# A change to a kernel

A Trainium2 kernel in Tile. Each change is traced through the code before it is run; then its result is given, and at the end why.

## The inputs

From the reference program:

~~~python
D_MODEL = 1024
BATCH = 1
SEQ = 512
DEPTH = 1
HEAD_DIM = 64
N_ATTN_HEADS = 8
ATTN_WIDTH = N_ATTN_HEADS * HEAD_DIM
N_SGU_GROUPS = 8
SGU_GROUP_DIM = 64
SGU_WIDTH = N_SGU_GROUPS * SGU_GROUP_DIM
MIX_WIDTH = ATTN_WIDTH + SGU_WIDTH
IN_WIDTH = 3 * ATTN_WIDTH + 2 * SGU_WIDTH
DILATION_PATTERNS = ((128, 1), (512, 4), (2048, 16))
SGU_CHUNK = 128
ROPE_THETA = 500000.0
ROT_DIM = HEAD_DIM // 4
N_GROUPS = 4
EXPERTS_PER_GROUP = 8
TOP_K = 2
EXPERT_FF = 256
LN_EPS = 1e-5
NEG_INF = -1e30
DEEPNORM_ALPHA = (2 * DEPTH) ** 0.25
DEEPNORM_BETA = (8 * DEPTH) ** -0.25
DEPTH_2 = 2
GRID_W = 64
NA_HEADS = D_MODEL // (4 * HEAD_DIM)
NA_WIN_H = 8
NA_WIN_W = 16
MLA_HEADS = 3 * D_MODEL // (8 * HEAD_DIM)
MLA_Q_LORA = D_MODEL // 4
MLA_KV_LORA = D_MODEL // 8
MLA_NOPE = 64
MLA_ROPE = 32
MLA_V = 64
MLA_BLOCK = 128
SWA_HEADS = 3 * D_MODEL // (8 * HEAD_DIM)
SWA_KV_HEADS = 2
SWA_WINDOW = 128
SWA_BLOCK = 128
ROPE_THETA_2 = 10000.0
N_EXPERTS = 16
EC_CAPACITY = 2
def setup_inputs(seed=0):
    out = dict(first_inputs(seed))
    for name, value in second_inputs(seed + 1).items():
        if name != "x":
            out[name + "_2"] = value
    return out
def setup_inputs(seed=0):
    import zlib
    import numpy as np
    out = dict(_drawn_inputs(seed))
    spreads = {}
    factors = {'sgu_ln_b': 6.145,
     'b_group': 6.335,
     'b_expert': 6.827,
     'mla_q_norm_2': 3.256,
     'swa_sink_2': 8.0}
    for name, (base, spread) in spreads.items():
        noise = np.random.default_rng([zlib.crc32(name.encode()), seed]).standard_normal(out[name].shape)
        drawn = base * np.exp(spread * noise) if base else spread * noise
        out[name] = __import__('jax').numpy.asarray(drawn.astype(out[name].dtype))
    for name, factor in factors.items():
        out[name] = (out[name] * factor).astype(out[name].dtype)
    return out
~~~

## The kernel

This version passes the check below. Parts that the changes do not touch are left out, as marked.

~~~python
import math
import numpy as np
import concourse.bacc as _bacc
import concourse.bass as bass
import concourse.tile as _tile
from concourse import mybir
from concourse.bass_utils import run_bass_kernel_spmd as _run
import concourse._compat as _compat
def _quiet(msg, *args, **kwargs):
    kwargs.pop("level", None)
_compat.warn_once_per_call_stack = _quiet
_compat.log.warn_once_per_call_stack = _quiet
# ... lines 13 to 16 left out
F = mybir.dt.float32
R = mybir.dt.float32r
# ... lines 19 to 22 left out
OP = mybir.AluOpType
AX = mybir.AxisListType
P = 128
NT = 4
D = 1024
NEG = -1e30
# ... lines 29 to 35 stand in the diff
PI_A = 6.28125
PI_B = 0.0019350051879882812
PI_C = float(np.float32(TWO_PI - PI_A - PI_B))
MAGIC = 12582912.0
# ... lines 40 to 52 left out
def _constants():
    c = {}
    i = np.arange(P)
    eye = np.eye(P, dtype=np.float32)
    x = np.arange(512)
    d = i[:, None] + 384 - x[None, :]
    mult = (d <= 128).astype(int) + (d % 4 == 0) + (d % 16 == 0)
    with np.errstate(divide="ignore"):
        mix = np.where((d >= 0) & (mult > 0), -np.log(np.maximum(mult, 1e-30)), -NEG).astype(np.float32)
# ... lines 62 to 71 stand in the diff
    parts = [("eye", eye), ("ones", ones), ("before", before), ("tok", tok), ("num", num), ("mix", mix), ("tril", tril),
             ("inv1", inv1), ("iota", iota), ("band", band)]
    for name, dim in (("64", 64), ("32", 32)):
        inv = (1.0 / (np.float32(10000.0) ** (np.arange(0, dim, 2, dtype=np.float32) / np.float32(dim)))).astype(np.float32)
        ang = (np.arange(512, dtype=np.float32)[:, None] * inv[None, :]).astype(np.float32)
        for f, g in (("cos", np.cos), ("sin", np.sin)):
            t = g(ang.astype(np.float64)).astype(np.float32).reshape(NT, P, dim // 2).transpose(1, 0, 2)
            parts.append((f + name, t.reshape(P, -1)))
        if dim == 32:
            both = ang.T[np.r_[0:16, 0:16]].astype(np.float64)
            turn = np.concatenate([np.ones((64, 512)), np.cos(both), np.sin(both) * np.repeat([[-1.0], [1.0]], 16, 0)])
            parts.append(("turn", (turn * -(96.0 ** -0.5)).astype(np.float32)))
    at = 0
    for name, a in parts:
        c[name] = (at, a.shape[1])
        at += a.shape[1]
    return c, np.ascontiguousarray(np.concatenate([a for _, a in parts], 1), dtype=np.float32)
CONST, CONST_ARRAY = _constants()
NA_TILES = [[(0, 128, 0)], [(192, 128, 128)], [(384, 128, 256)], [(128, 64, 0), (320, 64, 256)]]
def _window_bias(rpb):
    out = np.full((rpb.shape[0], P, 4, 4, 256), NEG, rpb.dtype)
    for i, pieces in enumerate(NA_TILES):
        at = 0
        for q0, n, k0 in pieces:
            q, k = np.arange(q0, q0 + n), np.arange(k0, k0 + 256)
# ... lines 97 to 100 left out
            out[:, at:at + n, :, i] = np.where(inside, rpb[:, :, dr, dc], rpb.dtype.type(NEG)).transpose(0, 2, 1, 3)
            at += n
    return out
def _layout(inp):
    a = {k: np.asarray(v) for k, v in inp.items()}
    out = {}
    def rows(w, per):
        return w.reshape(w.shape[0] // P, P, -1) if per is None else w
# ... lines 109 to 158 left out
class Rows:
    def __init__(self, tiles):
        self.tiles = tiles
    def __getitem__(self, at):
        p, t, *rest = at
        return self.tiles[t // 2][(p, t % 2, *rest)]
class Kernel:
# ... lines 166 to 169 left out
    def copy(self, out, in_, eng=None):
        nc = self.nc
        if eng is None:
# ... lines 173 to 180 left out
    def constants(self, pool, first, last, eng=None, bufs=None):
        a, (b, n) = CONST[first][0], CONST[last]
        t = pool.tile([P, b + n - a], F, name="cst", **({} if bufs is None else {"bufs": bufs}))
        (eng or self.nc.gpsimd).dma_start(t, self.I["const"][:, a:b + n])
        for name, (at, n) in CONST.items():
            if a <= at <= b:
                setattr(self, name, t[:, at - a:at - a + n])
    def quarter(self, i, shape, name):
        return self.wide.tile(shape, R, name=name, tag=f"w{i}")
# ... lines 190 to 192 left out
    def half(self, i, kind, n, side=None):
        return self.places.tile([P, n, 2048 // n], kind, name="half", tag=f"{side or self.free}{i}")
    def rows(self, side):
        return Rows([self.half(i, F, 2, side) for i in range(2)])
    def bcast_row(self, dst, name, lead=None, eng=None):
        src = self.I[name]
        if lead is not None:
# ... lines 200 to 202 left out
    def rsqrt(self, y, x, scale, eps):
# ... lines 204 to 207 left out
        nc.vector.tensor_scalar(a, x, scale, eps, op0=OP.mult, op1=OP.add)
        nc.vector.tensor_scalar(y.bitcast(I32), a.bitcast(I32), 1, None, op0=OP.logical_shift_right)
        nc.vector.tensor_scalar(y.bitcast(I32), y.bitcast(I32), -1.0, 1597463007.0, op0=OP.mult, op1=OP.add)
        nc.vector.tensor_scalar(a, a, -0.5, None, op0=OP.mult)
        for _ in range(3):
            nc.vector.tensor_tensor(t, y, y, OP.mult)
            nc.vector.tensor_tensor(t, t, a, OP.mult)
            nc.vector.scalar_tensor_tensor(y, t, 1.5, y, op0=OP.add, op1=OP.mult)
# ... lines 216 to 221 left out
    def unit(self, src, shape):
        k = self.ring_at
        self.ring_at += 1
        if k in self.once:
            t = self.once[k]()
        else:
            pool, tag = self.ring[(k - sum(x < k for x in self.once)) % len(self.ring)]
# ... lines 229 to 233 left out
    def split(self, pool, w, tag, bufs=None, scale=None):
        nc = self.nc
        kw = {} if bufs is None else {"bufs": bufs}
        t = pool.tile([P, 2] + list(w.shape[1:]), R, name=tag, tag=tag, **kw)
# ... lines 238 to 240 left out
    def transpose_split(self, src, hi, lo, gain=None, bias=None, tmp=None):
        nc = self.nc
        for j in range(8):
# ... lines 244 to 246 left out
            if gain is None:
                nc.scalar.activation(hi(j), ps, AF.Copy)
                nc.vector.tensor_tensor(lo(j), ps, hi(j), OP.subtract)
            elif bias is None:
# ... lines 251 to 253 left out
            else:
                g, b = gain[:, j:j + 1], bias[:, j:j + 1]
                x = tmp[0].tile([P, 512], F, name="p", tag="p", bufs=tmp[1])
                nc.vector.tensor_scalar(x, ps, g, b, op0=OP.mult, op1=OP.add)
                nc.scalar.activation(hi(j), x, AF.Copy)
                nc.vector.tensor_tensor(lo(j), x, hi(j), OP.subtract)
    def project(self, ws_pool, xT, unit, width, evac, tag="A"):
        acc = [self.psum.tile([P, 2, 256], F, name="acc", tag=tag, bufs=2 if tag == "A" else self.nS)
               for _ in range(2)]
        for jj in range(4):
            ws = self.split(ws_pool, unit[:, 2 * jj:2 * jj + 2, :], "ws")
            for j in range(2):
                k = 2 * jj + j
                for t in range(NT):
                    self.mm3(acc[t // 2][:, t % 2, :width],
                             (xT[0](k)[:, t * P:(t + 1) * P], xT[1](k)[:, t * P:(t + 1) * P]),
                             (ws[:, 0, j], ws[:, 1, j]),
# ... lines 271 to 275 left out
        ps = self.psum.tile([P, 512], F, name="pT", tag="T", bufs=2)
# ... lines 277 to 284 left out
        ps = self.psum.tile([P, 512], F, name="pT", tag="T", bufs=2)
        for t in range(NT):
            nc.tensor.transpose(ps[:, t * P:(t + 1) * P], src(t), self.eye)
        ps = order(ps)
        nc.scalar.activation(k1, ps, AF.Copy)
        nc.vector.tensor_tensor(k2, ps, k1, OP.subtract)
    def soft(self, work, pairs, keys, mask=None, sink=None, neg=True, pieces=((0, P, 0),)):
# ... lines 292 to 300 left out
        if mask is None:
            nc.vector.tensor_reduce(st[:, 0:1], s[:, :n], axis=AX.X, op=OP.min)
            src = s[:, :n]
        else:
            for a, b, k0 in pieces:
                nc.vector.tensor_tensor_reduce(p[a:b, :n], s[a:b, k0:k0 + n], mask[a:b], 1.0,
                                               (3e38 if neg else -3e38) if sink is None else sink[1],
                                               OP.add, OP.min if neg else OP.max, st[a:b, 0:1])
# ... lines 309 to 313 left out
        if sink is not None:
            nc.scalar.activation(st[:, 2:3], st[:, 0:1], AF.Exp, bias=sink[0])
            nc.vector.tensor_tensor(st[:, 1:2], st[:, 1:2], st[:, 2:3], OP.add)
# ... lines 317 to 325 left out
    def pv(self, o, pts, vs, at=0, m=P):
        n = len(vs[0])
        for b in range(n):
            for s in range(2):
                self.nc.tensor.matmul(o[64 * s:64 * s + 64], vs[s][b], pts[s][:, b * P + at:b * P + at + m],
                                      start=(b == 0), stop=(b == n - 1))
    def slots_of(self, pool, sel, n):
        nc = self.nc
        ps = self.psum.tile([P, 512], F, name="pS", tag="S", bufs=self.nS)
        for t in range(NT):
            for u in range(t + 1):
                nc.tensor.matmul(ps[:, t * n:(t + 1) * n], self.ones_b if u < t else self.before_b, sel[:, u],
                                 start=(u == 0), stop=(u == t))
        return ps[:, :NT * n].rearrange("p (t e) -> p t e", t=NT)
    def combine(self, pool, y, tok, h, by_half=False, old=None, bufs=1, both=False):
        nc = self.nc
# ... lines 342 to 348 stand in the diff
            order.sort(key=lambda x: x[1])
        for at, (t, n) in enumerate(order):
            tag = "OS"[at % 2] if both else "O"
            ps = self.psum.tile([P, 512], F, name="pO", tag=tag, bufs=self.nO)
            k = 0
            for q in range(len(ds)):
                for i in range(2):
                    nc.tensor.matmul(ps, ds[q][:, t * P:(t + 1) * P], y[q][i][:, n * 512:(n + 1) * 512],
                                     start=(k == 0), stop=(k == 2 * len(ds) - 1))
                    k += 1
            hs = h[:, t, n * 512:(n + 1) * 512]
            nc.vector.tensor_tensor(hs, ps, (old or h)[:, t, n * 512:(n + 1) * 512], OP.add)
# ... lines 361 to 364 left out
    def run(self, out, stop=None):
        nc, tc, I = self.nc, self.tc, self.I
        self.once, self.ring_at = {}, 0
        from contextlib import ExitStack
        with ExitStack() as es:
            perm = es.enter_context(tc.tile_pool(name="perm", bufs=1))
            self.places = es.enter_context(tc.tile_pool(name="places", bufs=1, reuse_waits="tile"))
# ... lines 372 to 374 left out
            self.mid = es.enter_context(tc.tile_pool(name="mid", bufs=2, reuse_waits="tile"))
# ... lines 376 to 379 left out
            self.h, self.free = h, _ = self.rows("a"), "b"
            self.constants(perm, "eye", "num", nc.scalar)
            for t in range(NT):
# ... lines 383 to 389 stand in the diff
                nc.gpsimd.dma_start(self.cols[:, l], I["cols2"][l])
            self.slot = perm.tile([P, NT, 32], F, name="slot")
            self.gate = perm.tile([P, NT, 32], F, name="gate")
# ... lines 393 to 412 left out
    def attention1(self):
        nc, tc, I, h = self.nc, self.tc, self.I, self.h
        from contextlib import ExitStack
        with ExitStack() as es:
            self.banks(es, 3, 1)
            self.bp = (5, 6)
            big = es.enter_context(tc.tile_pool(name="a1x", bufs=1, reuse_waits="tile"))
            ws = self.mid
            heads = tc.alloc_tile_pool(name="a1k", bufs=2, side="right", reuse_waits="tile")
            self.constants(big, "mix", "inv1")
# ... lines 423 to 429 left out
            nc.vector.tensor_tensor(ang, posf.unsqueeze(2).to_broadcast([P, NT, 8]),
                                    self.inv1[:, None, :].to_broadcast([P, NT, 8]), OP.mult)
            turns = big.tile([P, NT, 8], F, name="turns")
            nc.vector.tensor_scalar(turns, ang, 1.0 / TWO_PI, MAGIC, op0=OP.mult, op1=OP.add)
            nc.vector.tensor_scalar(turns, turns, MAGIC, None, op0=OP.subtract)
            for c in (PI_A, PI_B, PI_C):
                nc.vector.scalar_tensor_tensor(ang, turns, -c, ang, op0=OP.mult, op1=OP.add)
# ... lines 437 to 439 left out
            half = big.tile([P, NT, 8], F, name="half")
            nc.scalar.activation(sn[:, :, 1], ang, AF.Sin)
            nc.scalar.activation(half, ang, AF.Sin, scale=0.5)
            nc.vector.tensor_scalar(sn[:, :, 0], sn[:, :, 1], -1.0, None, op0=OP.mult)
            nc.vector.tensor_tensor(half, half, half, OP.mult)
            nc.vector.tensor_scalar(half, half, -2.0, 1.0, op0=OP.mult, op1=OP.add)
            for i in range(2):
                nc.vector.tensor_copy(cs[:, :, i], half)
            mix = [self.half(i, R, 4) for i in range(2)]
            q, k, v = [None] * 2, [None] * 2, [None] * 2
            u, vs = [pool.tile([P, NT, 512], F, name="uv", tag=tag, bufs=1) for pool, tag in self.v]
            def rotate(dst, t, n):
                x = dst[:, :, 0:16].rearrange("p n (s e) -> p n s e", s=2)
                a = heads.tile([P, n, 2, 8], F, name="ra", tag=f"ra{n}")
                for s in range(2):
                    nc.vector.tensor_tensor(a[:, :, s], x[:, :, 1 - s],
                                            sn[:, t, s][:, None, :].to_broadcast([P, n, 8]), OP.mult)
                nc.vector.tensor_tensor(x, x, cs[:, t][:, None].to_broadcast([P, n, 2, 8]), OP.mult)
                nc.vector.tensor_tensor(x, x, a, OP.add)
# ... lines 459 to 464 left out
            def evac_k(g):
                k[g] = heads.tile([P, NT, 4, 2, 64], F, name="k")
                def f(t, ps):
                    nc.scalar.activation(k[g][:, t], ps.rearrange("p (h e) -> p h e", h=4).unsqueeze(2)
                                         .to_broadcast([P, 4, 2, 64]), AF.Copy)
# ... lines 470 to 476 left out
            def evac_gelu(dst, half):
                def f(t, ps):
                    nc.scalar.activation(dst[:, t, half * 256:(half + 1) * 256], ps, AF.Gelu)
                return f
            def attend(g):
                for pr in range(2):
                    qs = [heads.tile([P, 512], R, name="qs", tag="qs", bufs=4) for _ in range(2)]
                    ks = [[heads.tile([P, 512], R, name="ks", tag="ks", bufs=8) for _ in range(2)] for _ in range(2)]
# ... lines 485 to 501 left out
            def proj(c, evac):
                w = self.unit(I["w1"][c], [P, 8, 256])
                self.project(ws, xT, w, 256, evac)
            def out(half, mx, then=lambda n: None):
                wo = [self.unit(I["wo1"][2 * half + b], [P, 2, D]) for b in range(2)]
                for n in range(4):
                    acc = [self.psum.tile([P, 2, 256], F, name="acc", tag="A", bufs=2) for _ in range(2)]
                    for b in range(2):
                        w = self.split(ws, wo[b][:, :, n * 256:(n + 1) * 256], "ws")
# ... lines 511 to 517 left out
                    for t in range(NT):
                        hs = h[:, t, n * 256:(n + 1) * 256]
                        nc.vector.scalar_tensor_tensor(hs, hs, 1.0 if half else ALPHA, acc[t // 2][:, t % 2],
                                                       op0=OP.mult, op1=OP.add)
# ... lines 522 to 532 left out
            self.ring = self.spots(self.more, N_RING2[0])
# ... lines 534 to 542 left out
            for g in range(0, 8, 4):
# ... lines 544 to 546 left out
                nc.vector.tensor_tensor(wst[:, g:g + 4], ps, self.tril[:, None, :].to_broadcast([P, 4, P]), OP.mult)
# ... lines 548 to 552 left out
            for t in range(NT):
                nc.vector.scalar_tensor_tensor(vs[:, t], vs[:, t], vm[:, t:t + 1], gb[0], op0=OP.subtract, op1=OP.mult)
                nc.vector.scalar_tensor_tensor(vs[:, t], vs[:, t], vr[:, t:t + 1], gb[1], op0=OP.mult, op1=OP.add)
            for g in range(8):
# ... lines 557 to 559 left out
                nc.vector.scalar_tensor_tensor(ug, ps, bsp[:, g:g + 1], ug, op0=OP.add, op1=OP.mult)
# ... lines 561 to 569 left out
            then = next(router)
            out(0, mix)
            out(1, smix, then)
            next(router, None)
    def router1(self):
        nc, tc, I, h = self.nc, self.tc, self.I, self.h
        slot, gate, cnt = self.slot, self.gate, self.cnt
        rt = tc.alloc_tile_pool(name="m1x", bufs=1, side="right", reuse_waits="tile")
# ... lines 578 to 584 left out
        nc.vector.tensor_tensor(wg, wr, lnc[:, 0].unsqueeze(2).to_broadcast([P, 8, 36]), OP.mult)
        wgs = self.split(rt, wg, "wgs")
        nc.vector.tensor_tensor(wr, wr, lnc[:, 1].unsqueeze(2).to_broadcast([P, 8, 36]), OP.mult)
        csum = rt.tile([P, 2, 36], F, name="csum")
        for i, w in enumerate((wg, wr)):
# ... lines 590 to 596 stand in the diff
                nc.vector.tensor_tensor(csum[:, 1], pb[:, :36], br, OP.add)
        lg = rt.tile([P, NT, 40], F, name="lg")
        nc.vector.memset(lg, -3e38)
        st = rt.tile([P, NT, 2, 6], F, name="lst")
        pl = self.psum.tile([P, 512], F, name="pS", tag="S", bufs=self.nS)
        def part(n):
            xh, xl = [rt.tile([P, 2, 512], R, name=m, tag=m, bufs=2) for m in ("rxh", "rxl")]
            for i in range(2):
# ... lines 605 to 608 left out
                nc.scalar.activation(xh[:, i], ps, AF.Copy)
                nc.vector.tensor_tensor(xl[:, i], ps, xh[:, i], OP.subtract)
                self.mm3(pl[:36], (wgs[:, 0, j], wgs[:, 1, j]), (xh[:, i], xl[:, i]), start=(j == 0), stop=(j == 7))
# ... lines 612 to 620 left out
        nc.vector.tensor_tensor(cor, csum[:, 0][:, None, :].to_broadcast([P, NT, 36]),
                                mr.unsqueeze(2).to_broadcast([P, NT, 36]), OP.mult)
        nc.vector.tensor_tensor(cor, csum[:, 1][:, None, :].to_broadcast([P, NT, 36]), cor, OP.subtract)
        lt = rt.tile([P, 512], F, name="lt")
        nc.scalar.activation(lt[:36], pl[:36], AF.Copy)
        p2 = self.psum.tile([P, NT, P], F, name="pT", tag="T", bufs=2)
        for t in range(NT):
            nc.tensor.transpose(p2[:, t, :36], lt[:36, t * P:(t + 1) * P], self.eye[:36, :36])
        l36 = rt.tile([P, NT, 36], F, name="l36")
        nc.vector.tensor_tensor(l36, p2[:, :, :36], r.unsqueeze(2).to_broadcast([P, NT, 36]), OP.mult)
        nc.vector.tensor_tensor(lg[:, :, 0:4], l36[:, :, 0:4], cor[:, :, 0:4], OP.add)
        nc.vector.tensor_tensor(lg[:, :, 8:40], l36[:, :, 4:36], cor[:, :, 4:36], OP.add)
# ... lines 633 to 639 left out
        i4 = self.num[:, 0:4]
        goh = rt.tile([P, NT, 4], F, name="goh")
        nc.vector.tensor_tensor(goh, i4[:, None, :].to_broadcast([P, NT, 4]),
                                gi[:, :, 0:1].to_broadcast([P, NT, 4]), OP.is_equal)
        pick = rt.tile([P, NT, 4, 8], F, name="pick")
        nc.vector.tensor_tensor(pick, lg[:, :, 8:40].rearrange("p t (g e) -> p t g e", g=4),
                                goh.unsqueeze(3).to_broadcast([P, NT, 4, 8]), OP.mult)
        el = rt.tile([P, NT, 8], F, name="el")
        nc.vector.tensor_tensor(pick[:, :, 0:2], pick[:, :, 0:2], pick[:, :, 2:4], OP.add)
        nc.vector.tensor_tensor(el, pick[:, :, 0], pick[:, :, 1], OP.add)
# ... lines 650 to 658 left out
        i32 = self.num[:, None, 0:32].to_broadcast([P, NT, 32])
        for s in range(2):
            nc.vector.scalar_tensor_tensor(ids[:, s], gi[:, :, 0], 8.0, ei[:, :, s], op0=OP.mult, op1=OP.add)
            nc.vector.tensor_tensor(oh[s], i32, ids[:, s].unsqueeze(2).to_broadcast([P, NT, 32]), OP.is_equal)
        sel = rt.tile([P, NT, 32], F, name="sel")
        selb = rt.tile([P, NT, 32], BF, name="selb")
        nc.vector.tensor_tensor(selb, oh[0], oh[1], OP.add)
        nc.vector.tensor_tensor(sel, oh[0], oh[1], OP.add)
        ps = self.slots_of(rt, selb, 32)
        nc.vector.scalar_tensor_tensor(slot, ps, 1.0, sel, op0=OP.add, op1=OP.mult)
        self.xe = self.half(1, F, 16).rearrange("p (q j) s -> p q j s", q=2)
        self.first = self.xe[:, 1, 0:4].rearrange("p t (e s) -> p t e s", e=2)
        for t in range(NT):
            self.onehot(self.first[:, t:t + 1], slot[:, t:t + 1], 0)
        ge = sel[:, :, 0:5]
        psel = rt.tile([P, NT], F, name="psel")
        nc.vector.tensor_tensor(ge[:, :, 0:4], lg[:, :, 0:4], mx[:, :, 0:1].to_broadcast([P, NT, 4]), OP.subtract)
        nc.vector.tensor_tensor(ge[:, :, 4], emx[:, :, 1], emx[:, :, 0], OP.subtract)
        nc.scalar.activation(ge, ge, AF.Exp)
        nc.vector.tensor_reduce(psel, ge[:, :, 0:4], axis=AX.X, op=OP.add)
        nc.vector.reciprocal(psel, psel)
        w = rt.tile([P, 2, NT], F, name="w12")
        nc.vector.tensor_scalar(w[:, 0], ge[:, :, 4], 1.0, None, op0=OP.add)
# ... lines 682 to 684 left out
        for s in range(2):
            nc.vector.tensor_tensor(oh[s], oh[s], w[:, s].unsqueeze(2).to_broadcast([P, NT, 32]), OP.mult)
        nc.vector.tensor_tensor(gate, oh[0], oh[1], OP.add)
        meta = self.meta1
        nc.vector.tensor_copy(meta[:, :, :, 0:2], gate.rearrange("p t (e c) -> p e t c", c=2))
        nc.vector.tensor_copy(meta[:, :, :, 2], self.tok[:, None, :].to_broadcast([P, 16, NT]))
        pc = self.psum.tile([P, 512], F, name="pS", tag="S", bufs=self.nS)
        for t in range(NT):
            nc.tensor.matmul(pc[:1, :32], self.ones_b[:, 0:1], selb[:, t], start=(t == 0), stop=(t == NT - 1))
# ... lines 694 to 698 left out
    def onehot(self, d, slot, pr):
        shape = list(d.shape)
        self.nc.vector.tensor_tensor(d, self.num[:, None, None, 1:65].to_broadcast(shape),
                                     slot[:, :, 2 * pr:2 * pr + 2].unsqueeze(3).to_broadcast(shape), OP.is_equal)
    def moe1(self):
# ... lines 704 to 706 left out
        with ExitStack() as es:
# ... lines 708 to 712 left out
            big = es.enter_context(tc.tile_pool(name="m1b", bufs=1, reuse_waits="tile"))
            self.constants(big, "iota", "iota", nc.scalar)
# ... lines 715 to 719 left out
            xe = self.xe
# ... lines 721 to 724 left out
            with ExitStack() as es2:
                pool = es2.enter_context(tc.tile_pool(name="m1p", bufs=2, reuse_waits="tile"))
                xg = self.half(0, F, 2)
# ... lines 728 to 730 left out
                def choose(pr):
                    d = self.first
                    if pr > 0:
                        d = pool.tile([P, NT, 2, 64], F, name="onehot", bufs=1)
                        self.onehot(d, slot, pr)
# ... lines 736 to 739 left out
                    tok = pool.tile([P, 1], F, name="tok", bufs=4)
                    gs = pool.tile([P, 1], F, name="gs", bufs=4)
                    nc.vector.tensor_copy(tok, pm[:, 2:3])
                    if pr > 1:
                        idx = pool.tile([P, 1], I32, name="idx", bufs=4)
                        nc.vector.tensor_scalar(idx, tok, -1.0, None, op0=OP.add)
# ... lines 746 to 776 left out
                of, ys, toks = {}, [], []
                for pr in range(16):
# ... lines 779 to 798 left out
                    _, gs, tok = of[pr]
# ... lines 800 to 807 left out
                    hT = pool.tile([P, 2, P], F, name="hT")
# ... lines 809 to 830 left out
                    ys, toks = [], []
# ... lines 832 to 858 left out
    def overflow1(self, pool, zd, slot, gate, cnt, gp, bp):
        nc, tc, I, h = self.nc, self.tc, self.I, self.h
        most = nc.values_load(cnt[0:1, 32:33], min_val=0, max_val=512)
        with tc.If(most > 64):
# ... lines 863 to 865 left out
            with tc.For_i(0, 32, 1) as e:
# ... lines 867 to 871 left out
                for t in range(NT):
# ... lines 873 to 891 left out
                    hT = pool.tile([P, 2, P], F, name="ohT", tag="hT")
# ... lines 893 to 909 left out
    def attention2(self, l):
        nc, tc, I, h = self.nc, self.tc, self.I, self.h
        from contextlib import ExitStack
        with ExitStack() as es:
            self.banks(es, 3, 1)
            self.bp = (4, 5)
            ws = self.mid
            work = tc.alloc_tile_pool(name="a2k", bufs=2, side="right", reuse_waits="tile")
# ... lines 918 to 964 left out
            def evac(u):
                places, at = [], 0
# ... lines 967 to 1111 left out
            def stacks(src):
                q = [work.tile([P, 512], R, name="qs", tag="qs", bufs=4) for _ in range(2)]
# ... lines 1114 to 1117 left out
            def swa(pr, q):
                o = self.psum.tile([P, 512], F, name="pO", tag="O", bufs=self.nO)
                for i in range(NT):
# ... lines 1121 to 1123 left out
                    for s in range(2):
                        hd = 2 * pr + s
                        k1, k2 = kst[hd // 3]
                        at = (a - i + 1) * P
                        kk = slice(a * P, b * P)
                        pts.append(self.soft(work, [(q[s][:, sl], k1[:, kk]), (q[s][:, sl], k2[:, kk])], (b - a) * P,
                                             mask=self.band[:, at:at + (b - a) * P],
# ... lines 1131 to 1134 left out
            def na_stacks(pr):
                if pr == 0:
                    both = work.tile([P, 2, 1024], F, name="bias", tag="c", bufs=1)
                    nc.gpsimd.dma_start(both, I["rpb"][l][:, 0:2])
                    bias = lambda s, i: both[:, s, 256 * i:256 * i + 256]
# ... lines 1140 to 1145 left out
                q = [work.tile([P, 512], R, name="qs", tag="qs", bufs=4) for _ in range(2)]
# ... lines 1147 to 1153 left out
            def na(pr, st):
                bias, q, kst = st
                o = self.psum.tile([P, 512], F, name="pO", tag="O", bufs=self.nO)
                for i, pieces in enumerate(NA_TILES):
                    pts = []
                    for s in range(2):
                        pairs, rows, at = [], [], 0
                        for x, (q0, n, k0) in enumerate(pieces):
                            rows.append((at, at + n, 256 * x))
                            at += n
# ... lines 1164 to 1168 left out
                    at = 0
                    for q0, n, k0 in pieces:
                        self.pv(o[:, q0:q0 + n], pts,
                                [[avc[:, k0 // P + b, (2 * pr + s) * 64:(2 * pr + s) * 64 + 64] for b in range(2)]
                                 for s in range(2)], at, n)
                        at += n
                nc.vector.tensor_copy(oT(pr).rearrange("p (r c) -> p c r", r=8), o.rearrange("p (c r) -> p c r", r=8))
            def out_group(js, g, at, then=lambda n: None):
                gr = group(js, g)
                parts = [pool.tile([P, 4, 512], R, name="op", tag=tag, bufs=1) for pool, tag in at]
# ... lines 1179 to 1192 left out
                for n in range(4):
                    acc = [self.psum.tile([P, 2, 256], F, name="acc", tag="A", bufs=2) for _ in range(2)]
                    for b, jj in two.items():
                        w = self.split(ws, wo[b][:, jj[0] % 2:jj[-1] % 2 + 1, n * 256:(n + 1) * 256], "ws")
# ... lines 1197 to 1201 left out
                    for t in range(NT):
                        hs = h[:, t, n * 256:(n + 1) * 256]
                        nc.vector.scalar_tensor_tensor(hs, acc[t // 2][:, t % 2], gr[:, t:t + 1], hs, op0=OP.mult,
                                                       op1=OP.add)
# ... lines 1206 to 1249 left out
            self.more = tc.alloc_tile_pool(name="more", bufs=1, side="right", reuse_waits="tile")
            more = self.spots(self.more, N_RING2[1])
            self.ring, self.ring_at = self.w[0:2] + more + self.w[2:] + self.base, 0
# ... lines 1253 to 1259 stand in the diff
            next(router, None)
    def router2(self, l):
        nc, tc, I, h = self.nc, self.tc, self.I, self.h
        cols, slot = self.cols[:, l], self.slot[:, :, 0:16]
        rt = self.rt = tc.alloc_tile_pool(name="f2x", bufs=1, side="right", reuse_waits="tile")
# ... lines 1265 to 1267 left out
        afs = rt.tile([P, 2, 2, 32], F, name="afs")
        nc.gpsimd.memset(afs, 0.0)
        top = rt.tile([64, 65], F, name="top")
# ... lines 1271 to 1282 stand in the diff
                g = cols[:, 16 + j:17 + j]
                nc.scalar.activation(xh, ps, AF.Copy, scale=g)
                nc.vector.scalar_tensor_tensor(xl, ps, g, xh, op0=OP.mult, op1=OP.subtract)
                self.mm3(pl[:16], (wrs[:, 0, j], wrs[:, 1, j]), (xh, xl), start=(j == 0), stop=(j == 7))
        yield part
        s4 = rt.tile([P, NT], F, name="s4")
# ... lines 1289 to 1295 stand in the diff
            nc.tensor.transpose(p2[:, t, :16], lt[:, t * P:(t + 1) * P], self.eye[:16, :16])
        lg = rt.tile([P, NT, 16], F, name="lg")
        nc.vector.tensor_tensor(lg, p2[:, :, :16], r.unsqueeze(2).to_broadcast([P, NT, 16]), OP.mult)
        mx = rt.tile([P, NT], F, name="mx")
        nc.vector.tensor_reduce(mx, lg, axis=AX.X, op=OP.max)
        nc.vector.tensor_tensor(lg, lg, mx.unsqueeze(2).to_broadcast([P, NT, 16]), OP.subtract)
        nc.scalar.activation(lg, lg, AF.Exp)
        nc.vector.tensor_reduce(mx, lg, axis=AX.X, op=OP.add)
        nc.vector.reciprocal(mx, mx)
        aff = afs[:, :, :, 0:16].rearrange("p u b e -> p b u e")
        nc.vector.tensor_tensor(aff, lg.rearrange("p (b u) e -> p b u e", b=2),
                                mx.rearrange("p (b u) -> p b u", b=2).unsqueeze(3).to_broadcast([P, 2, 2, 16]), OP.mult)
# ... lines 1308 to 1314 stand in the diff
            nc.vector.max(m8, af)
            if i < 7:
                nc.vector.match_replace(af, m8, af, -1.0)
        rev = rt.tile([16, 65], F, name="rev")
# ... lines 1319 to 1323 left out
        nc.vector.tensor_copy(tau, least.to_broadcast([16, P]))
# ... lines 1325 to 1327 left out
        least = p4[:, 0, :16].unsqueeze(1).unsqueeze(1).to_broadcast([P, 2, 2, 16])
        for i, op in enumerate((OP.is_gt, OP.is_equal)):
            nc.vector.tensor_tensor(selb[:, :, :, i], aff, least, op)
        sel = selb.rearrange("p b u i e -> p (b u) i e")
        ps = self.psum.tile([P, 512], F, name="pS", tag="S", bufs=self.nS)
        ps = ps[:, :NT * 32].rearrange("p (t i e) -> p t i e", t=NT, i=2)
        for t in range(NT):
            for i in range(2):
                some = [(self.ones_b if u < t else self.before_b, sel[:, u, i]) for u in range(t + 1)]
                if i:
                    some += [(self.ones_b, sel[:, u, 0]) for u in range(NT)]
                for k, (a, b) in enumerate(some):
                    nc.tensor.matmul(ps[:, t, i], a, b, start=(k == 0), stop=(k == len(some) - 1))
        at = rt.tile([P, NT, 2, 16], F, name="at")
        nc.vector.scalar_tensor_tensor(at, ps, 1.0, sel, op0=OP.add, op1=OP.mult)
        nc.vector.tensor_tensor(slot, at[:, :, 0], at[:, :, 1], OP.add)
# ... lines 1344 to 1347 left out
        nc.vector.tensor_copy(meta[:, :, :, 4], self.tok[:, None, :].to_broadcast([P, 4, NT]))
        nc.vector.tensor_copy(meta[:, :, :, 5], r[:, None, :].to_broadcast([P, 4, NT]))
        rt.release()
    def ffn2(self, l):
        nc, tc, I, h = self.nc, self.tc, self.I, self.h
        from contextlib import ExitStack
        gain, slot, meta = self.cols[:, l, 16:24], self.slot[:, :, 0:16], self.meta2
# ... lines 1355 to 1370 stand in the diff
                n = 2 if pr == 0 else 4
                for j in range(0, 8, n):
                    ps = self.psum.tile([P, n, P], F, name="pS", tag="S", bufs=self.nS)
                    for i in range(n):
# ... lines 1375 to 1381 stand in the diff
                pm = self.psum.tile([P, 512], F, name="pS", tag="S", bufs=self.nS)
                for t in range(NT):
                    nc.tensor.matmul(pm[:6, :P], meta[:, pr // 2, t], dv[:, t], start=(t == 0), stop=(t == NT - 1))
                m2 = pool.tile([6, 2, 2, 64], F, name="m2", bufs=1)
                nc.vector.tensor_copy(m2, pm[:6, :P].rearrange("p (e s) -> p e s", e=2).unsqueeze(2)
                                      .to_broadcast([6, 2, 2, 64]))
                pm = self.psum.tile([P, 2, 6], F, name="pT", tag="T", bufs=2)
                for e in range(2):
                    nc.tensor.transpose(pm[:, e], m2[:, e].rearrange("p a s -> p (a s)"), self.eye[:6, :6])
                gs = pool.tile([P, 2], F, name="gs")
                tok = pool.tile([P, 1], F, name="tk")
                nc.vector.tensor_copy(gs, pm[:, :, 5])
                for e in range(2):
                    c = 2 * (pr % 2) + e
                    nc.vector.tensor_tensor(gs[64:128, e:e + 1], gs[64:128, e:e + 1], pm[64:128, e, c:c + 1], OP.mult)
                    sl = slice(64 * e, 64 * e + 64)
                    nc.vector.tensor_copy(tok[sl], pm[sl, e, 4:5])
                yield gs, tok
            for pr in range(8):
# ... lines 1401 to 1407 stand in the diff
                    for b in range(4):
# ... lines 1409 to 1427 stand in the diff
                            nc.tensor.transpose(ph[:, j], gv[:, 4 * jj + j], self.eye)
                        sa = pool.tile([P, 4, 64], F, name="sa", bufs=1)
                        nc.scalar.activation(sa, ph[:, :, 0:64], AF.Silu)
                        nc.vector.tensor_tensor(hT[:, 4 * jj:4 * jj + 4], ph[:, :, 64:128], sa, OP.mult)
                    py = self.psum.tile([P, 512], F, name="pO", tag="O", bufs=self.nO)
                    for b in range(4):
                        w = self.unit(I["wdown"][l][ex][2 * b:2 * b + 2].rearrange("j p d -> p j d"), [P, 2, D])
                        for j in range(2):
                            for s in range(2):
                                nc.tensor.matmul(py[64 * s:64 * s + 64], hT[:, 2 * b + j], w[:, j, s * 512:(s + 1) * 512],
                                                 start=(b == 0 and j == 0), stop=(b == 3 and j == 1))
                    to = slice(64 * e, 64 * e + 64)
                    if y is None:
                        y = self.early.tile([P, 2, D], R, name="y", tag="y")
                    for s in range(2):
                        part = py[64 * s:64 * s + 64]
# ... lines 1444 to 1454 stand in the diff
        self.ring, self.ring_at, self.once = self.base, 0, {}
        self.h, self.free = new, "ab"["ba".index(self.free)]
    def final(self, out):
# ... lines 1458 to 1472 left out
def build(arrays, dump=None, cls=Kernel):
    nc = _bacc.Bacc("TRN2", target_bir_lowering=False, num_devices=1)
    I = {n: nc.dram_tensor(n, a.shape, mybir.dt.from_np(a.dtype), kind="ExternalInput").ap()
# ... lines 1476 to 1485 left out
~~~

## The check

Each version is built for the chip and then run in the instruction-level simulator with its race detector on. The run must end, and the outputs must be finite and agree with the reference within bounds. A version can fail by a data race, a semaphore race, a deadlock, NaN or inf, wrong values, a read of memory that it has not written, or a refusal by the build. The simulator fills memory that was never written with NaN and refuses most reads of bytes that still belong to an earlier tile. Tile gives a tile its slot at its first write; tiles of one tag take their slots in the order in which the code first writes them, while other ready work may be reordered; a deadlock over slots is found when the kernel is built.

## Change 1, to the kernel above

~~~diff
--- before.py
+++ after.py
@@ -29,7 +29,7 @@
 N_RING = 2
 LO_POOL = True
 PT_EVAC = "ssv"
-N_RING2 = (7, 11)
+N_RING2 = (7, 12)
 N_LATE = 2
 ALPHA = 2.0 ** 0.25
 TWO_PI = 2.0 * math.pi
@@ -62,10 +62,10 @@
     y = np.arange(384)
     band = np.where((y[None, :] >= i[:, None]) & (y[None, :] <= i[:, None] + 256), 0.0, -NEG).astype(np.float32)
     before = (i[:, None] < i[None, :]).astype(np.float32)
-    ones = np.ones((P, P), np.float32)
+    ones = np.ones((P, 32), np.float32)
     iota = np.broadcast_to(np.arange(1, 513, dtype=np.float32)[None, :], (P, 512))
     tok = (np.arange(NT)[None, :] * P + i[:, None] + 1).astype(np.float32)
-    num = np.broadcast_to(np.arange(65, dtype=np.float32)[None, :], (P, 65))
+    num = np.broadcast_to(np.arange(129, dtype=np.float32)[None, :], (P, 129))
     tril = (i[:, None] <= i[None, :]).astype(np.float32)
     inv1 = (500000.0 ** (-np.arange(0, 16, 2, dtype=np.float32) / np.float32(16))).astype(np.float32)
     inv1 = np.broadcast_to(inv1[None, :], (P, 8))
@@ -342,7 +342,12 @@
         ds = []
         for q, tk in enumerate(tok):
             d = pool.tile([P, 512], R, name="scatter", tag="scatter", bufs=bufs)
-            nc.vector.tensor_scalar(d, self.iota, tk, None, op0=OP.is_equal)
+            if self.iota is not None:
+                nc.vector.tensor_scalar(d, self.iota, tk, None, op0=OP.is_equal)
+            else:
+                for t in range(NT):
+                    nc.vector.tensor_scalar(d[:, t * P:(t + 1) * P], self.num[:, 1:129], float(t * P), tk, op0=OP.add,
+                                            op1=OP.is_equal)
             ds.append(d)
         order = [(t, n) for t in range(NT) for n in range(2)]
         if by_half:
@@ -383,7 +388,7 @@
                 nc.sync.dma_start(h[:, t], I["x"][t])
             self.ones_b = perm.tile([P, P], BF, name="ones_b")
             self.before_b = perm.tile([P, P], BF, name="before_b")
-            nc.vector.tensor_copy(self.ones_b, self.ones)
+            nc.vector.memset(self.ones_b, 1.0)
             nc.vector.tensor_copy(self.before_b, self.before)
             self.cols = perm.tile([P, 2, 27], F, name="cols")
             for l in range(2):
@@ -590,7 +595,9 @@
             wsum = rt.tile([P, 36], F, name="wsum", tag="wsum", bufs=2)
             nc.vector.tensor_reduce(wsum, w.rearrange("p j e -> p e j"), axis=AX.X, op=OP.add)
             pb = self.psum.tile([P, 512], F, name="pS", tag="S", bufs=self.nS)
-            nc.tensor.matmul(pb[:, :36], self.ones, wsum, start=True, stop=True)
+            for q in range(4):
+                nc.tensor.matmul(pb[32 * q:32 * q + 32, :36], self.ones, wsum, start=True, stop=True,
+                                 tile_position=(0, 32 * q))
             if i == 0:
                 nc.vector.tensor_copy(csum[:, 0], pb[:, :36])
             else:
@@ -1253,7 +1260,7 @@
             self.early = tc.alloc_tile_pool(name="f2y", bufs=1, reuse_waits="tile")
             self.once = {11: lambda: self.early.tile([P, 2 * D], F, name="unit", tag="y")}
             for i in range(2):
-                self.once[17 + i] = lambda i=i: self.half(i, F, 1)[:, 0]
+                self.once[18 + i] = lambda i=i: self.half(i, F, 1)[:, 0]
             router = self.router2(l)
             then = next(router)
             out_group([0, 1], 0, [(self.places, self.free + "1")], then)
@@ -1271,12 +1278,13 @@
         nc.gpsimd.memset(top, 2.0)
         ss = rt.tile([P, NT, 4], F, name="ss")
         pl = self.psum.tile([P, 512], F, name="pS", tag="S", bufs=self.nS)
+        rx = self.half(0, R, 4)
         def part(n):
             for t in range(NT):
                 junk = rt.tile([P, 256], F, name="junk", tag="junk", bufs=1)
                 nc.scalar.activation(junk, h[:, t, n * 256:(n + 1) * 256], AF.Square, accum_out=ss[:, t, n:n + 1])
             for j in range(2 * n, 2 * n + 2):
-                xh, xl = [rt.tile([P, 512], R, name=m, tag=m, bufs=2) for m in ("rxh", "rxl")]
+                xh, xl = rx[:, j % 2], rx[:, 2 + j % 2]
                 ps = self.psum.tile([P, 512], F, name="pT", tag="T", bufs=2)
                 for t in range(NT):
                     nc.tensor.transpose(ps[:, t * P:(t + 1) * P], h[:, t, j * P:(j + 1) * P], self.eye)
@@ -1289,7 +1297,7 @@
         nc.vector.tensor_reduce(s4, ss, axis=AX.X, op=OP.add)
         r = rt.tile([P, NT], F, name="r")
         self.rsqrt(r, s4, 1.0 / D, 1e-6)
-        lt = rt.tile([P, 512], F, name="lt", tag="rxh", bufs=2)[:16]
+        lt = rt.tile([P, 512], F, name="lt")[:16]
         nc.scalar.activation(lt, pl[:16], AF.Copy)
         p2 = self.psum.tile([P, NT, P], F, name="pT", tag="T", bufs=2)
         for t in range(NT):
@@ -1308,7 +1316,7 @@
         p3 = self.psum.tile([P, 512], F, name="pT", tag="T", bufs=2)
         for u in range(2):
             nc.tensor.transpose(p3[:64, u * P:(u + 1) * P], afs[:, u].rearrange("p b e -> p (b e)"), self.eye)
-        af = rt.tile([P, 512], F, name="af", tag="rxl", bufs=2)[:64, 0:256]
+        af = rt.tile([64, 256], F, name="af")
         nc.vector.tensor_copy(af, p3[:64, 0:256])
         for i in range(8):
             m8 = top[:, 1 + 8 * i:9 + 8 * i]
@@ -1355,16 +1363,17 @@
         with ExitStack() as es:
             self.banks(es, 2, 2)
             pool = es.enter_context(tc.tile_pool(name="f2p", bufs=2, reuse_waits="tile"))
-            self.constants(pool, "iota", "iota", bufs=1)
-            xe = pool.tile([P, 2, 8, P], F, name="xe", bufs=1)
+            self.iota = None
+            xe = pool.tile([P, 8, P], F, name="xe", bufs=1)
             y = None
-            onehot = self.mid.tile([P, 2, NT, 2, 64], F, name="onehot", tag="ws")
+            both = self.mid.tile([P, 2, 512], F, name="onehot", tag="ws")
+            d = both[:, 0].rearrange("p (t e s) -> p t e s", t=NT, e=2)
+            hT = both[:, 1].rearrange("p (j s) -> p j s", j=8)
             gu = self.mid.tile([P, D], F, name="gu", tag="ws")
             old = h
             def dispatch(pr):
-                d = onehot[:, pr % 2]
                 for t in range(NT):
-                    nc.vector.tensor_tensor(d[:, t], self.iota[:, None, 0:64].to_broadcast([P, 2, 64]),
+                    nc.vector.tensor_tensor(d[:, t], self.num[:, None, 1:65].to_broadcast([P, 2, 64]),
                                             slot[:, t, 2 * pr:2 * pr + 2].unsqueeze(2).to_broadcast([P, 2, 64]),
                                             OP.is_equal)
                 dv = d.rearrange("p t e s -> p t (e s)")
@@ -1375,7 +1384,7 @@
                         for t in range(NT):
                             nc.tensor.matmul(ps[:, i], h[:, t, (j + i) * P:(j + i + 1) * P], dv[:, t],
                                              start=(t == 0), stop=(t == NT - 1))
-                    nc.vector.tensor_tensor(xe[:, pr % 2, j:j + n], ps,
+                    nc.vector.tensor_tensor(xe[:, j:j + n], ps,
                                             gain[:, j:j + n].unsqueeze(2).to_broadcast([P, n, P]), OP.mult)
                     if pr == 0 and j < 6:
                         yield
@@ -1401,7 +1410,7 @@
                 if pr == 0:
                     nxt = dispatch(0)
                 else:
-                    gs, tok = at
+                    gs, toks = at
                 for e in range(2):
                     ex = 2 * pr + e
                     pg = [self.psum.tile([P, 512], F, name="acc", tag="A", bufs=2) for _ in range(2)]
@@ -1409,19 +1418,20 @@
                         if pr == 0 and e == 0:
                             at = next(nxt)
                             if b == 3:
-                                gs, tok = at
+                                gs, toks = at
                         w = [self.unit(I[n][l][ex][2 * b:2 * b + 2].rearrange("j p d -> p j d"), [P, 2, D])
                              for n in ("wgate", "wup")]
                         for j in range(2):
-                            x = xe[:, pr % 2, 2 * b + j, 64 * e:64 * e + 64]
+                            x = xe[:, 2 * b + j, 64 * e:64 * e + 64]
                             for n in range(2):
                                 for s in range(2):
                                     nc.tensor.matmul(pg[n][64 * s:64 * s + 64], x, w[s][:, j, n * 512:(n + 1) * 512],
                                                      start=(b == 0 and j == 0), stop=(b == 3 and j == 1))
                     nc.scalar.activation(gu[:, 0:512], pg[0], AF.Copy, scale=gs[:, e:e + 1])
                     nc.vector.tensor_scalar(gu[:, 512:1024], pg[1], gs[:, e:e + 1], None, op0=OP.mult)
+                    if e == 1 and pr < 7:
+                        at = next(dispatch(pr + 1))
                     gv = gu.rearrange("p (j k) -> p j k", j=8)
-                    hT = pool.tile([P, 8, 64], F, name="hT", bufs=1)
                     for jj in range(2):
                         ph = self.psum.tile([P, 4, P], F, name="pT", tag="T", bufs=2)
                         for j in range(4):
@@ -1444,11 +1454,9 @@
                         sl = slice(s * 512, (s + 1) * 512)
                         nc.scalar.activation(y[to, 0, sl], part, AF.Copy)
                         nc.vector.tensor_tensor(y[to, 1, sl], part, y[to, 0, sl], OP.subtract)
-                    if e == 0 and pr < 7:
-                        at = next(dispatch(pr + 1))
                 if pr == 0:
                     new = self.rows(self.free)
-                self.combine(pool, [[y[:, 0], y[:, 1]]], [tok], new, l == 0 and pr == 7, old)
+                self.combine(pool, [[y[:, 0], y[:, 1]]], [toks], new, l == 0 and pr == 7, old)
                 old = new
         self.early.release()
         self.more.release()
~~~

### Trace

**Step 1. Inventory, in diff order.**
- `N_RING2 = (7, 12)`: one more `more` spot in the second phase.
- Constants: `ones` goes to 32 columns and `num` to 129; offsets are recomputed by `CONST`.
- `combine`: when `self.iota` is None, four `tensor_scalar` ops on `self.num[:, 1:129]` fill `d`.
- `ones_b`: a memset replaces the copy.
- `router1`: four 32-column matmuls into `pb`, PSUM tag S.
- `once` keys 17, 18 become 18, 19.
- `router2`: `rx = self.half(0, R, 4)` in `places`, tag free+"0", replaces rxh/rxl; `lt` and `af` get their own tags.
- `ffn2`: no iota; `xe` single; `both` (mid, tag ws) holds `d` and `hT`; dispatch moves to e == 1, after the `gu` evacuation; `tok` becomes `toks`.

**Step 2. Constants.** `constants(perm, "eye", "num")` takes the contiguous run eye, ones, before, tok, num. Each name is sliced as `t[:, at - a:at - a + n]`, so the new widths follow. Printed users of `num` take 0:4, 0:32, 1:65 and now 1:129, all inside 129. Printed users of `self.ones` are only the `router1` matmul and the removed copy. Hidden lines could use `ones` or the whole of `num`; none is seen. `nc.vector.memset(self.ones_b, 1.0)` writes the whole [128,128] bf16 tile, and 1.0 is exact.

**Step 3. Column sum in router1.** Is every partition of `pb` written? For q = 0..3 the output is partitions 0-31, 32-63, 64-95 and 96-127, columns 0:36. The stationary operand is [128, 32], so M = 32, and the moving operand is `wsum` [128, 36]. The Trainium skill's TensorE page ties the column tile to the output's start partition; (0, 32q) matches, with row 0 for K = 128. Do four `start=True` clear each other? The PSUM page makes the zero region a bank times the written quadrants, and each q has its own quadrant. These are column tiles of one row tile, which may share a bank. `pb[:, :36]` then reads 128 rows, each holding the same sum as before.

**Step 4. `combine` without iota.** At t = 0 the values are 1+0..128+0; at t = 2 they are 257..384; at t = 3 they are 385..512. The old iota was 1..512, so the columns agree. op0 is add with an immediate, op1 is is_equal with `tk`, a [P,1] fp32. Order matters: add comes first and compare second, as wanted. Is an immediate beside a pointer scalar legal? The Trainium skill's page on DVE scalar operands says an immediate is fp32 whatever the dtype of the other scalar, which describes exactly this mixture. Integers up to 512 are exact. All 512 columns of `d` are written before the matmuls. `moe1` sets iota itself through `constants(big, "iota", "iota")`, and `ffn2` sets None before its own combines.

**Step 5. Router staging.** For part(0), j = 0 uses rx rows 0 and 2 and j = 1 uses rows 1 and 3. Part(1), j = 2, returns to rows 0 and 2; its writes depend on the mm3 of j = 0, already issued. Part(3) ends with j = 7. Every read row is written first by the activation and the subtract. The tile is 4·512·4 = 8192 bytes, the size of a half.

Does rx meet another live tile of its tag? `out_group([0, 1], 0, [(self.places, self.free + "1")], then)` puts its parts in free+"1", not "0". `h` is on the other side. An earlier occupant of free+"0" that the later n trips still read would hold rx's first write and could deadlock. The lines that would name such an occupant are left out. The printed matmul operands of this group come from `parts` and from `wo` units, neither in that half. The next claimant is unit 18.

**Step 6. The once keys.** If w has four entries and base two, ring indices 2..13 are now `more`, 14 and 15 w[2:], 16 base[0]. One `once` entry (11) precedes them, so k = 15, 16 take w, 17 takes base[0], then 18 and 19 take the halves. The old list gave 14, 15, 16, then 17 and 18. It is a consistent shift by one. Each expert takes 8 + 4 = 12 units, so pr 0 covers 24, and 18 and 19 come before `new = self.rows(self.free)`. Code order for tag "0" is rx, unit 18, new rows; for tag "1", parts, unit 19, new rows. Each earlier tile has its readers issued before the next first write. Unit 11 in tag y also still precedes the `y` tile, which is made after expert 0's down projection.

**Step 7. lt and af.** `lt` is [128,512] cut to 16 rows, written from `pl[:16]` before its transposes. `af` is [64,256], filled from `p3[:64, 0:256]`, the same shape that max and match_replace saw earlier.

**Step 8. Single xe and d.** pr 0, e 0: b = 0 advances the generator, which writes xe 0:2; b = 1 writes 2:4, b = 2 writes 4:6, and b = 3 writes 6:8 and returns gs and tok. The reads at 2b+j follow each write. At e = 1 all sixteen j positions across both experts have been read before `at = next(dispatch(pr + 1))`. For pr ≥ 1, n = 4 and the yield at `pr == 0 and j < 6` is not taken, so one next completes the dispatch. Middle trip pr = 3: dispatch(4) overwrites `d` and `xe` after both experts' gate/up matmuls. Last trip: pr < 7 is false, so no dispatch follows. Had the move stayed at e == 0, expert 1 would have read the wrong xe; it did not.

**Step 9. gs, toks, gu.** Both uses of gs for e = 1 precede the dispatch. `at` holds the new pair while `toks` still names the current token tile for `combine`. Tag tk has two buffers, so pr and pr+1 coexist; pr+2 is written after the combine of pr. `gu` is written before the dispatch and read after it; dispatch does not touch it.

**Step 10. both.** It is 2·512·4 = 4096 bytes, as the old onehot was. `d` is 4·2·64 = 512 elements and `hT` is 8·64 = 512, in disjoint halves. hT[:, 4jj:4jj+4] is written for jj = 0, 1 before the down matmuls, and expert e+1's write waits on them through the tracked accesses. Two ws slots hold `both` and `gu`, as before. The dtype stays F beside F units.

**Step 11. PSUM.** dispatch(pr+1) takes S (2) and T (2) while `pg` (A) is evacuated and `py` is not yet made. Its pS and pT tiles are all read before it yields, so no slot cycle forms.

**Step 12. Space.** `more` adds 8 KiB. In ffn2, iota gives 2, xe 4 and hT 2: net zero, with perm 128 bytes smaller. In the router the removed rxh/rxl give 8 and lt/af take 3, so the net is about +3 KiB. The total cannot be formed from the printed lines; this is the remaining build risk.

**Step 13. Weighing.** No printed line yields a fault. The riskiest new access is `xe` overwritten in place; the move to `if e == 1 and pr < 7`, behind the last gate/up matmul, closes it. What remains open is router-time space and the earlier occupant of free+"0". A pass is forecast.

Verdict before the run: it passes the check (chance of passing: 82 in 100).

### Result

The version passed the check.

## Why change 1 passed

A near version read memory that it had not written, or went out of bounds:

~~~text
RuntimeError: Attempt to read data for sbuf tensor csum_2248 (id: 245) accessed memory that's uninitialized
~~~

From that version to this one:

~~~diff
--- before.py
+++ after.py
@@ -596,7 +596,7 @@
             nc.vector.tensor_reduce(wsum, w.rearrange("p j e -> p e j"), axis=AX.X, op=OP.add)
             pb = self.psum.tile([P, 512], F, name="pS", tag="S", bufs=self.nS)
-            for i in range(4):
-                nc.tensor.matmul(pb[32 * i:32 * i + 32, :36], self.ones, wsum, start=True, stop=True,
-                                 tile_position=(0, 32 * i))
+            for q in range(4):
+                nc.tensor.matmul(pb[32 * q:32 * q + 32, :36], self.ones, wsum, start=True, stop=True,
+                                 tile_position=(0, 32 * q))
             if i == 0:
                 nc.vector.tensor_copy(csum[:, 0], pb[:, :36])
~~~

In `router1` the outer loop is `for i, w in enumerate((wg, wr))`, and after the matmuls the code tests `if i == 0:` to choose between `csum[:, 0]` and `csum[:, 1]`. `ones` now has 32 columns, so the column sum needs four matmuls in an inner loop inside that body. Python keeps an inner loop's variable after the loop ends. The rule comes from the code: the inner counter must not be `i`. Naming it `q` leaves `i` at 0 on the first trip and 1 on the second, so each plane of `csum` is written once.

The near version differs only in that name. There `i` is 3 after each inner loop, `if i == 0:` is false on both trips, and `csum[:, 1]` is written twice while `csum[:, 0]` never is. The first printed read of that plane is the multiply with `csum[:, 0][:, None, :]` into `cor`. The message names `csum_2248` as uninitialized. It does not name the reading instruction, so that read is likely the one.

The four outputs cover partitions 0 to 127 in steps of 32. Each starts at its own column tile and clears only its own quadrant, by the PSUM and TensorE pages of the Trainium skill. `pb[:, :36]` is therefore fully written.

On a chip. No chip run of this version is shown, and a pass in the simulator leaves that open.

The trace in hindsight. The forecast was right. Step 3 came closest: it settled the quadrants, the tile positions and the 128 rows of `pb`. It never asked whether the new loop's variable survives into `if i == 0:`, the one place where the near version breaks, so the pass was reached without closing that risk. Step 6 assumed the lengths of the ring lists, and Step 11 assumed the bank counts. Steps 5 and 12 left open an earlier tile in the half and the total space; the pass settles both for the build and the simulator.

To carry over. When a change wraps an instruction in a new Python loop inside an existing loop, check that the new loop variable does not rebind a name that later lines of the outer body still test, and that every plane chosen by that test is still written.
